# A change to a kernel

A Trainium2 kernel in raw Bass. Each change is traced through the code before it is run; then its result is given, and at the end why.

## The inputs

From the reference program:

~~~python
D_MODEL = 1024
BATCH = 1
SEQ = 128
DEPTH = 1
DEC_BATCH = 1
DEC_SEQ = 512
PAST_LEN = 128
GRID_W = 64
N_FOURIER_GROUPS = 4
FOURIER_GROUP_DIM = 128
D_FOURIER = N_FOURIER_GROUPS * FOURIER_GROUP_DIM
RWKV_HEAD_DIM = 64
D_RWKV = D_MODEL
N_RWKV_HEADS = D_RWKV // RWKV_HEAD_DIM
LORA_W = 64
LORA_A = 64
LORA_G = 128
N_DIR = 2
SHORT_CONV = 3
GN_EPS = 64e-5
N_EXPERTS = 16
CAPACITY_FACTOR = 2
D_EXPERT = 2048
LN_EPS = 1e-5
DEEPNORM_ALPHA = (2.0 * DEPTH) ** 0.25
DEEPNORM_BETA = (8.0 * DEPTH) ** -0.25
IN_WIDTHS = (D_FOURIER, 3 * D_RWKV, N_DIR * LORA_W, N_DIR * LORA_A, LORA_G, D_MODEL, D_MODEL)
D_IN = sum(IN_WIDTHS)
SPLIT_POINTS = tuple(sum(IN_WIDTHS[:i + 1]) for i in range(len(IN_WIDTHS) - 1))
kernel_name = "fnet_rwkv7_ec_moe_diffusion_step"
_drawn_inputs = setup_inputs
def setup_inputs(seed: int = 0) -> dict:
    key = jax.random.key(seed)
    ks = iter(jax.random.split(key, 40))
    nrm = lambda shape, s: jax.random.normal(next(ks), shape, jnp.float32) * s
    D, R, H, N, E, L = D_MODEL, D_RWKV, N_RWKV_HEADS, RWKV_HEAD_DIM, N_EXPERTS, DEPTH
    conv_center = jnp.zeros((SHORT_CONV, 1), jnp.float32).at[SHORT_CONV // 2].set(1.0)
    return {
        "x_prompt": nrm((BATCH, SEQ, D), 1.0),
        "x_sample": nrm((DEC_BATCH, DEC_SEQ, D), 1.0),
        "state_fwd": nrm((DEC_BATCH, L, H, N, N), 0.5),
        "state_bwd": nrm((DEC_BATCH, L, H, N, N), 0.5),
        "c": nrm((DEC_BATCH, D), 1.0),
        "c_ctx": nrm((D,), 1.0),
        "w_ada": nrm((L, D, 6 * D), 0.5 * D ** -0.5),
        "b_ada": nrm((L, 6 * D), 0.02),
        "w_in": nrm((L, D, D_IN), D ** -0.5),
        "conv_w": conv_center + nrm((L, SHORT_CONV, 3 * R), 0.2),
        "w_decay0": jax.random.uniform(next(ks), (L, N_DIR, R), jnp.float32, -6.0, -1.0),
        "w_decay_up": nrm((L, N_DIR, LORA_W, R), 0.1 * LORA_W ** -0.5),
        "a0": nrm((L, N_DIR, R), 0.1),
        "a_up": nrm((L, N_DIR, LORA_A, R), 0.1 * LORA_A ** -0.5),
        "g_up": nrm((L, LORA_G, R), LORA_G ** -0.5),
        "k_k": 0.85 + nrm((L, R), 0.05),
        "k_a": 1.0 + nrm((L, R), 0.05),
        "r_k": nrm((L, H, N), 0.1),
        "gn_g": 1.0 + nrm((L, R), 0.05),
        "gn_b": nrm((L, R), 0.02),
        "w_fo": nrm((L, D_FOURIER, D), D_FOURIER ** -0.5),
        "w_ro": nrm((L, R, D), R ** -0.5),
        "w_out": nrm((L, D, D), DEEPNORM_BETA * D ** -0.5),
        "ln1_g": 1.0 + nrm((L, D), 0.05),
        "ln1_b": nrm((L, D), 0.02),
        "w_router": nrm((L, D, E), D ** -0.5),
        "w_e1": nrm((L, E, D, D_EXPERT), D ** -0.5),
        "w_e3": nrm((L, E, D, D_EXPERT), D ** -0.5),
        "w_e2": nrm((L, E, D_EXPERT, D), DEEPNORM_BETA * D_EXPERT ** -0.5),
        "ln2_g": 1.0 + nrm((L, D), 0.05),
        "ln2_b": nrm((L, D), 0.02),
    }
def setup_inputs(seed=0):
    import zlib
    import numpy as np
    out = dict(_drawn_inputs(seed))
    spreads = {}
    factors = {'state_fwd': 8.0,
     'state_bwd': 8.0,
     'w_decay_up': 7.616,
     'gn_g': 27.6,
     'gn_b': 64.0,
     'ln1_b': 2.833,
     'ln2_b': 2.772}
    for name, (base, spread) in spreads.items():
        noise = np.random.default_rng([zlib.crc32(name.encode()), seed]).standard_normal(out[name].shape)
        drawn = base * np.exp(spread * noise) if base else spread * noise
        out[name] = __import__('jax').numpy.asarray(drawn.astype(out[name].dtype))
    for name, factor in factors.items():
        out[name] = (out[name] * factor).astype(out[name].dtype)
    return out
~~~

## The kernel

This version passes the check below. Parts that the changes do not touch are left out, as marked.

~~~python
from contextlib import ExitStack
import numpy as np
import concourse.bass as bass
from concourse import mybir
F32, F32R, BF16 = mybir.dt.float32, mybir.dt.float32r, mybir.dt.bfloat16
ALU = mybir.AluOpType
ACT = mybir.ActivationFunctionType
P = 128
DM = 1024
KD = DM // P
LAT, CTX = 512, 128
TOK = LAT + CTX
NT = TOK // P
CT = NT - 1
HD = 64
# ... lines 16 to 21 left out
CAP = CAP_L + CAP_C
FQ = 4
FW = DE // FQ
# ... lines 25 to 60 left out
def front_phase(nc, d, ident, x, lora):
# ... lines 62 to 64 left out
    GROUPS = [(0, FG), (COL_LORA, 3)] + [(COL_RKV + n * DM, KD) for n in range(3)] + [(COL_GATE + n * DM, KD) for n in range(2)]
# ... lines 66 to 74 left out
    with ExitStack() as ctx:
        sb = lambda n, s, dt=F32: ctx.enter_context(nc.sbuf_tensor(n, s, dt))
        sem = lambda n: ctx.enter_context(nc.semaphore(n))
# ... lines 78 to 113 left out
        s_z, s_zs, s_f, s_fs, s_fo = sem("s_dft1_mm"), sem("s_dft1_sb"), sem("s_dft2_mm"), sem("s_dft2_sb"), sem("s_dft_out")
# ... lines 115 to 260 left out
        def _(pe):
# ... lines 262 to 293 left out
            def dft1(g):
# ... lines 295 to 299 left out
                last.then_inc(s_z, 1)
            def dft2(g):
                pe.wait_ge(s_zs, g + 1)
# ... lines 303 to 344 left out
        def _(act):
            def high(ch):
# ... lines 347 to 350 left out
                act.activation(w_hi[ch % 2][:, :, 0:n * P], raw[ch % 3][:, :, 0:n * P], ACT.Copy).then_inc(s_hi, 1)
# ... lines 352 to 355 left out
            for k in range(KD):
# ... lines 357 to 362 left out
                act.activation(h_hi[:, k, :], h_raw[:, k, :], ACT.Copy).then_inc(s_hhi, 1)
            high(1)
            for c in range(T_ALL):
# ... lines 366 to 368 left out
                if T_LORA <= c < T_RKV:
                    n = c - T_LORA
                    act.activation(split(lora[n][:, :]), tile_of(c), (ACT.Tanh, ACT.Copy, ACT.Sigmoid)[n]).then_inc(s_bya, 1)
                if c >= T_RKV:
# ... lines 373 to 375 left out
                    if c < T_GATE:
                        col = 3 * KD + n
                        act.activation(split(ob[q][:, :]), tile_of(c), ACT.Copy, scale=conv[:, col:col + 1]).then_inc(s_mid, 1)
                    else:
                        act.activation(split(ob[q][:, :]), tile_of(c), ACT.Sigmoid).then_inc(s_bya, 1)
                if c + 1 == END[ch] and ch + 2 < NCH:
                    high(ch + 2)
                if c + 1 in DFT2_AT:
                    g = DFT2_AT[c + 1]
                    act.wait_ge(s_z, g + 1)
                    if g >= 2:
                        act.wait_ge(s_f, g - 1)
                    act.activation(z[:, g % 2, 0:CT, :], wide[2][:, :].rearrange("p (t n) -> p t n", t=CT), ACT.Copy)
                    act.activation(z[:, g % 2, CT, :], wide[3][:, 0:2 * P], ACT.Copy)
                    act.drain().then_inc(s_zs, 1)
def scan_phase(nc, d, ident, lora, spare):
    NG, NPROB = NT, 4
    ORDER = [0, 3, 1, 2, 4]
    POS = {g: n for n, g in enumerate(ORDER)}
    GROUPS, CHUNKS, BANKS = ((0, 2), (2, 4), (4, 5)), (slice(0, 4, 3), slice(1, 3, 1), slice(4, 5, 1)), ((0, 1), (2, 3), (4, 5))
    TOP = LEVELS - 1
    steps = [(b, l) for l in range(1, LEVELS) for b in range(len(GROUPS))]
    NS, NGR = len(steps), len(GROUPS)
    ND = sum(l < TOP for _, l in steps)
    dcount = np.cumsum([l < TOP for _, l in steps]).tolist()
    HALVES = (slice(0, HD), slice(HD, P))
# ... lines 402 to 407 stand in the diff
    CHAIN = [CT, 0, 1, 2, 3]
    with ExitStack() as ctx:
        sb = lambda n, s, dt=F32: ctx.enter_context(nc.sbuf_tensor(n, s, dt))
        sem = lambda n: ctx.enter_context(nc.semaphore(n))
        par, cur = sb("par", [P, NPAR, KD]), [sb(f"par_cur{n}", [P, NPAR]) for n in range(2)]
        headones, eps = sb("headones_sb", [P, P]), sb("eps_sb", [P, 2])
        causal, levels = sb("causal_sb", [P, 2, 3, P], BF16), sb("levels_sb", [P, TOP, 2, HD], BF16)
        level0, eye = sb("level0_sb", [P, 2, HD], BF16), sb("eye_sb", [P, HD])
        one = sb("one_sb", [P, 1])
        w_dec, w_rate, w_g = sb("w_dec", [P, P]), sb("w_rate", [P, P]), sb("w_g", [P, P])
        rkv, kk = sb("rkv_T", [P, 3, TOK]), sb("kk_T", [P, TOK])
        r, k, v_ = [rkv[:, n, :] for n in range(3)]
        bonus = [sb(f"bonus{n}", [P, TOK]) for n in range(2)]
        sg = [sb(f"sg{n}", [P, TOK]) for n in range(2)]
        rate = [sb(f"rate{n}", [P, TOK]) for n in range(2)]
        G, e1, e2 = sb("G_T", [P, TOK]), sb("e1_T", [P, TOK]), sb("e2_T", [P, TOK])
        AR = [[sb(f"AR{m}{n}", [P, NT, 2, P]) for n in range(2)] for m in range(2)]
        K = [sb(f"K{n}", [P, TOK]) for n in range(2)]
        B = [sb(f"B{n}", [P, TOK]) for n in range(2)]
        Kt = [[sb(f"Kt{m}{n}", [P, NT, P]) for n in range(2)] for m in range(2)]
        Bt = [[sb(f"Bt{m}{n}", [P, NT, P]) for n in range(2)] for m in range(2)]
        Vt = [sb(f"Vt{m}", [P, NT, P]) for m in range(2)]
        half, eT = sb("half_total", [P, 2, NT]), [sb(f"exp_total{m}", [P, 2, 2, NT]) for m in range(2)]
        NRR = sb("NRR", [P, NG * NPROB, 3, P])
# ... lines 432 to 438 stand in the diff
        Sctx, Sfirst, Xs = [[sb(f"{x}{n}", [P, P]) for n in range(2)] for x in ("Sctx", "Sfirst", "Xs")]
        state_out = sb("state_out", [P, 2, P])
        F = [ctx.enter_context(nc.psum_tensor(f"ps_scan{n}", [P, 1024], F32)) for n in range(4)]
        bank = lambda n: F[n // 2][:, n % 2 * 512:(n % 2 + 1) * 512]
        b_z, b_dt = (lambda b: bank(BANKS[b][0])), (lambda b: bank(BANKS[b][1]))
        b_pair = lambda p: bank((0, 2, 1, 3)[p % 4])
        b_m = lambda h: bank(4 + h)
        b_chain = lambda dr, c: bank((4 if c == CT else 2) + dr)
        wide_of = lambda t, b: t[:, GROUPS[b][0]:GROUPS[b][1], :, :]
        ps_of = lambda bk, b, n=NPROB: bk[:, 0:(GROUPS[b][1] - GROUPS[b][0]) * n * HD].rearrange("p (c q n) -> p c q n", q=n, n=HD)
        U = lambda dr, c: M[:, c, 2 * dr, :]
        Sp = lambda dr, c: Sfirst[dr][:, :] if c == latent(dr, 0) else M[:, c, 2 * dr + 1, :]
        wide = ((0, LAT), (LAT, TOK))
        s_const, s_masks, s_parps, s_clear = sem("s_scan_const"), sem("s_masks"), sem("s_par_ps"), sem("s_states_clear")
        s_rkv, s_wup, s_wg, s_stin = sem("s_rkv"), sem("s_w_up"), sem("s_w_g"), sem("s_state_in")
        s_turn, s_kk, s_pe_turn = sem("s_turn"), sem("s_kk"), sem("s_pe_turn")
        s_cur, s_job, s_free = sem("s_par_cur"), sem("s_front_mm"), sem("s_front_read")
        s_sig, s_sq, s_rt = sem("s_sigmoids"), sem("s_k_squared"), sem("s_norm_root")
        s_G, s_e, s_eu, s_kb, s_bon = (sem("s_G"), sem("s_exp"), sem("s_exp_used"), sem("s_kb"),
                                               sem("s_bonus_in"))
        s_front = sem("s_front_done")
        s_a, s_am, s_m, s_ms = sem("s_pair_mm"), sem("s_pair_sb"), sem("s_m_mm"), sem("s_m_sb")
        s_tt0, s_ti, s_mo, s_full = sem("s_tt_start"), sem("s_t_start"), sem("s_m_off"), sem("s_tt_full")
        s_z, s_zs, s_dtt, s_dt, s_tt, s_t = (sem("s_z_mm"), sem("s_z_sb"), sem("s_dtt_mm"), sem("s_dt_mm"), sem("s_tt"),
                                             sem("s_t"))
        s_sp, s_x, s_xs, s_u, s_us, s_sn, s_s = (sem("s_state_scaled"), sem("s_x_mm"), sem("s_x_sb"), sem("s_u_mm"),
# ... lines 465 to 467 left out
        s_mu, s_yc, s_ysq, s_g, s_gs, s_var, s_vare, s_std, s_yg, s_ygo = (
            sem("s_mean_mm"), sem("s_y_centred"), sem("s_y_sq"), sem("s_g_mm"), sem("s_g_sb"), sem("s_var_mm"),
            sem("s_var_eps"), sem("s_std"), sem("s_yg"), sem("s_yg_out"))
        block = ctx.enter_context(nc.Block())
        rows = [("w_decay0", 0, 16), ("a0", 16, 16), ("k_k", 32, 8), ("k_a", 40, 8), ("r_k", 48, 8), ("gn_g", 56, 8), ("gn_b", 64, 8)]
        par_rows = Z[:, 0, 0:2, :].rearrange("p q n -> p (q n)")
# ... lines 474 to 484 left out
        def _(sp):
# ... lines 486 to 500 left out
            def load_rkv(i, first=False):
                if not first:
                    await_(s_front, i)
                sp.dma_start(rkv[:, :, :], d["rkv"][bass.ds(i, 1), :, :, :].rearrange("a n p t -> p (a n) t")).then_inc(s_rkv, 16)
            def loads(i, first=False):
                if not first:
# ... lines 507 to 521 left out
            def store_tile(i):
                await_(s_yg, i + 1)
                sp.dma_start(d["yg"][:, bass.ds(i, 1), :].rearrange("p a n -> p (a n)"), y).then_inc(s_ygo, 16)
# ... lines 525 to 550 left out
            sp.wait_ge(s_ygo, 16 * KD + 16)
        @block.gpsimd
        def _(g_):
# ... lines 554 to 562 left out
            def body(i, m, first, last):
                def tt_start(n):
                    g_.wait_ge(s_ms, i * NG + n + 1)
# ... lines 566 to 569 left out
                def t_start(b):
# ... lines 571 to 574 left out
                    flat = wide_of(T, b).rearrange("p c q n -> p (c q) n")
                    g_.tensor_tensor(flat, flat, eye[:, :].unsqueeze(1).broadcast_to([P, (GROUPS[b][1] - GROUPS[b][0]) * NPROB, HD]), ALU.add).then_inc(s_ti, 1)
                def m_off(n):
                    b, l = steps[n]
                    if l > 1:
                        g_.wait_ge(s_z, i * NS + n - NGR + 1)
# ... lines 581 to 584 left out
                for b in range(NGR):
# ... lines 586 to 588 left out
                for b in range(NGR):
                    t_start(b)
                for n in range(NGR, ND):
# ... lines 592 to 594 left out
        def _(act):
            chunks = lambda t: t.rearrange("p (t n) -> p t n", t=NT)
            ps = F[3][:, 0:TOK]
            def front(n, i, m):
                c = cur[m]
                done = lambda j: act.wait_ge(s_job, NJ * i + JOBS.index(j) + 1)
                if n in (J_DEC0, J_DEC1, J_RATE0, J_RATE1):
# ... lines 602 to 606 left out
                    act.activation(dst[:, :], ps, ACT.Sigmoid, bias=c[:, col:col + 1]).then_inc(s_free, 1)
# ... lines 608 to 611 left out
                if n == J_NORM:
                    done(n)
                    act.activation(e2[:, :], ps, ACT.Ln, bias=eps[:, 0:1]).then_inc(s_free, 1)
                    act.drain()
                    act.activation(e2[:, :], e2[:, :], ACT.Exp, scale=-0.5).then_inc(s_rt, 1)
                if n == J_VT:
                    done(n)
                    act.activation(Vt[m][:, :, :], chunks(ps), ACT.Copy).then_inc(s_free, 1)
                if n == J_ST:
                    done(n)
                    act.activation(S[m][0][:, :], ps[:, 0:P], ACT.Copy)
                    act.activation(S[m][1][:, :], ps[:, P:2 * P], ACT.Copy).then_inc(s_free, 1)
                if n in (J_KT0, J_BT0, J_KT1, J_BT1):
                    done(n)
                    dst = {J_KT0: Kt[m][0], J_BT0: Bt[m][0], J_KT1: Kt[m][1], J_BT1: Bt[m][1]}[n]
                    act.activation(dst[:, :, :], chunks(ps), ACT.Copy).then_inc(s_free, 1)
                for at, dr, which in ((J_RATE1, 0, (0, 1)), (J_VT, 0, (2,)), (J_BT0, 1, (0, 1)), (J_NONE1, 1, (2,))):
                    if n != at:
                        continue
                    if which[0] == 0:
                        act.wait_ge(s_G, 2 * i + dr + 1)
                        act.activation(eT[m][:, dr, 0, :], half[:, dr, :], ACT.Exp, scale=-DECAY)
                        act.activation(eT[m][:, dr, 1, :], half[:, dr, :], ACT.Exp, scale=-2 * DECAY)
                    exps = ((G, -DECAY), (sg[0], -DECAY), (G, DECAY)) if dr == 0 else ((sg[1], DECAY), (G, DECAY), (sg[1], -DECAY))
                    for q in which:
                        src, scale = exps[q]
                        e = 3 * dr + q
                        if e == 1:
                            act.wait_ge(s_kk, i + 1)
                        if e >= 2:
                            act.wait_ge(s_eu, 6 * i + e - 1)
                        act.activation((e1, e2)[e % 2][:, :], src[:, :], ACT.Exp, scale=scale).then_inc(s_e, 1)
            def norm(n, i):
                if n == 0:
                    act.wait_ge(s_yc, i + 1)
                    act.activation(e2[:, :], y, ACT.Square).then_inc(s_ysq, 1)
                if n == 1:
                    act.wait_ge(s_var, i + 1)
                    act.activation(e2[:, :], ps, ACT.Ln, bias=eps[:, 1:2], scale=1.0 / HD).then_inc(s_vare, 1)
                    act.drain()
# ... lines 652 to 658 stand in the diff
                    if kind == "X":
                        act.wait_ge(s_x, i * 2 * NT + 2 * CHAIN.index(n) + dr + 1)
                        if CHAIN.index(n):
                            act.wait_ge(s_u, i * 2 * NT + 2 * CHAIN.index(n) - 1 + dr)
                        act.activation(Xs[dr][:, :], b_chain(dr, c)[:, 0:P], ACT.Copy).then_inc(s_xs, 1)
                    if kind == "U":
                        act.wait_ge(s_u, i * 2 * NT + 2 * CHAIN.index(n) + dr + 1)
                        act.activation(U(dr, c), b_chain(dr, c)[:, P:2 * P], ACT.Copy).then_inc(s_us, 1)
            def body(i, m, first, last):
                for n, g in enumerate(ORDER):
                    act.wait_ge(s_m, i * NG + n + 1)
                    for h in range(2):
                        act.activation(TD[:, n, h::2, :], b_m(h)[:, 3 * HD:5 * HD].rearrange("p (e n) -> p e n", e=2), ACT.Copy)
                        ins = act.activation(Mq[:, g, :, h, :], b_m(h)[:, 0:3 * HD].rearrange("p (e n) -> p e n", e=3), ACT.Copy)
                    ins.then_inc(s_ms, 1)
                    if not first:
# ... lines 675 to 686 stand in the diff
                            act.wait_ge(s_dtt, i * NS + NGR * rd + b + 1)
                            for dr, hs in enumerate(HALVES):
                                ins = act.activation(TT[hs, CHUNKS[b], 2 * dr:2 * dr + 2, HALVES[1 - dr]], ps_of(b_z(b), b, 2)[hs], ACT.Copy)
                            ins.then_inc(s_full, 1)
# ... lines 691 to 696 stand in the diff
                act.wait_ge(s_sout, 64 * i + 64)
                act.activation(state_out[:, :, :], bank(5)[:, 0:2 * P].rearrange("p (e n) -> p e n", e=2), ACT.Copy).then_inc(s_sos, 1)
            for n in range(NSLOT):
                front(n, 0, 0)
            tiles(act, body)
            for n in range(NG):
                norm(n, KD - 1)
        @block.tensor
        def _(pe):
            pe.wait_ge(s_const, 16 * N_CONST)
            pe.transpose(F[0][:, 0:72], par_rows[0:72, :], ident[0:72, 0:72]).then_inc(s_parps, 1)
            def front(n, i, m):
                if n not in JOBS:
                    return
                pe.wait_ge(s_free, NJ * i + JOBS.index(n) + 1)
                if n in (J_DEC0, J_DEC1, J_RATE0, J_RATE1):
                    w, x = (w_dec, lora[0]) if n in (J_DEC0, J_DEC1) else (w_rate, lora[1])
                    a = LORA * (n in (J_DEC1, J_RATE1))
                    pe.wait_ge(s_wup, 32 * i + 32)
                    for c0, c1 in wide:
                        last = pe.matmul(F[3][:, c0:c1], w[a:a + LORA, :], x[a:a + LORA, c0:c1], start=True, stop=True)
                if n == J_NORM:
                    pe.wait_ge(s_sq, i + 1)
                    for c0, c1 in wide:
# ... lines 721 to 738 left out
            def norm(n, i, fronts):
                if n == 0:
                    pe.wait_ge(s_free, NJ * fronts + 1)
                    pe.wait_ge(s_ys, i + 1)
                    for c0, c1 in wide:
                        last = pe.matmul(F[3][:, c0:c1], headones[:, :], y[:, c0:c1], start=True, stop=True)
                    last.then_inc(s_mu, 1)
                if n == 1:
                    pe.wait_ge(s_yc, i + 1)
                    pe.wait_ge(s_ysq, i + 1)
                    for c0, c1 in wide:
                        last = pe.matmul(F[3][:, c0:c1], headones[:, :], e2[:, c0:c1], start=True, stop=True)
                    last.then_inc(s_var, 1)
                if n == 2:
                    pe.wait_ge(s_vare, i + 1)
                    pe.wait_ge(s_wg, 16 * i + 16)
                    for c0, c1 in wide:
                        last = pe.matmul(F[3][:, c0:c1], w_g[:, :], lora[2][:, c0:c1], start=True, stop=True)
                    last.then_inc(s_g, 1)
            def pair_products(i, m, n):
                g = ORDER[n]
                for dr in range(2):
                    for h in range(2):
                        p = NPROB * n + 2 * dr + h
                        hs = slice(h * HD, (h + 1) * HD)
                        out = b_pair(p)
                        if p >= 4:
                            pe.wait_ge(s_am, i * NG * NPROB + p - 3)
                        pe.matmul(out[:, 0:2 * P], K[dr][hs, g * P:(g + 1) * P], AR[m][dr][hs, g, :, :], start=True, stop=True)
                        pe.matmul(out[:, 2 * P:3 * P], B[dr][hs, g * P:(g + 1) * P], AR[m][dr][hs, g, 1, :], start=True, stop=True).then_inc(s_a, 1)
                if n >= 1:
                    pe.wait_ge(s_ms, i * NG + n)
                pe.sem_inc(s_pe_turn, 1)
                at = lambda x: slice(g * P + x * HD, g * P + (x + 1) * HD)
                for dr in range(2):
                    for x, xs in enumerate(HALVES):
                        for h, hs in enumerate(HALVES):
                            pe.matmul(b_m(h)[xs, dr * HD:(dr + 1) * HD], AR[m][dr][hs, g, 0, xs], B[dr][hs, at(x)], start=True, stop=True)
                    for h, hs in enumerate(HALVES):
                        pe.matmul(b_m(h)[HALVES[1 - dr], 2 * HD:3 * HD], AR[m][dr][hs, g, 0, HALVES[1 - dr]], B[dr][hs, at(dr)], start=True, stop=True)
                for dr in range(2):
                    for x, xs in enumerate(HALVES):
                        for h, hs in enumerate(HALVES):
                            last = pe.matmul(b_m(h)[xs, (3 + dr) * HD:(4 + dr) * HD], B[dr][hs, at(x)], AR[m][dr][hs, g, 0, xs], start=True, stop=True)
                last.then_inc(s_m, 1)
            def z_step(i, n):
                b, l = steps[n]
                if l < TOP:
                    pe.wait_ge(s_mo, i * ND + n + 1)
                if l == 1:
                    pe.wait_ge(s_tt0, i * NG + GROUPS[b][1])
                else:
                    pe.wait_ge(s_tt, i * ND + n - NGR + 1)
                pe.sem_inc(s_pe_turn, 1)
                for c, p in enumerate(range(*GROUPS[b])):
                    if l < TOP:
                        for q in range(NPROB):
                            for hs in HALVES:
                                last = pe.matmul(ps_of(b_z(b), b)[hs, c, q, :], Mo[hs, p, q, :], TD[hs, p, q, :], start=True, stop=True)
                    else:
                        g = ORDER[p]
                        for h in range(2):
                            for dr, hs in enumerate(HALVES):
                                os_ = HALVES[1 - dr]
                                last = pe.matmul(ps_of(b_z(b), b, 2)[hs, c, h, :], Mq[os_, g, 2, h, :], TT[os_, g, 2 * dr + h, os_], start=True, stop=True)
                last.then_inc(s_z, 1)
            def t_step(i, n):
                b, l = steps[n]
                pe.wait_ge(s_zs, i * NS + n + 1)
                if l == 1:
                    pe.wait_ge(s_ti, i * NGR + b + 1)
                else:
                    pe.wait_ge(s_t, i * ND + n - NGR + 1)
                pe.sem_inc(s_pe_turn, 1)
                for c, p in enumerate(range(*GROUPS[b])):
                    if l == TOP:
                        for h in range(2):
                            for dr, hs in enumerate(HALVES):
                                last = pe.matmul(ps_of(b_z(b), b, 2)[hs, c, h, :], T[hs, p, 2 * dr + h, :], Z[hs, p, h, :], start=True, stop=True)
                    else:
                        for q in range(NPROB):
                            for hs in HALVES:
                                last = pe.matmul(ps_of(b_z(b), b)[hs, c, q, :], T[hs, p, q, :], Z[hs, p, q, :], start=True, stop=True)
                last.then_inc(s_dtt, 1)
                if l < TOP:
                    for c, p in enumerate(range(*GROUPS[b])):
                        for q in range(NPROB):
                            for hs in HALVES:
                                last = pe.matmul(ps_of(b_dt(b), b)[hs, c, q, :], Z[hs, p, q, :], T[hs, p, q, :], start=True, stop=True)
                    last.then_inc(s_dt, 1)
            def part(i, m, n, kind):
                at, k = i * 2 * NT + 2 * CHAIN.index(n), CHAIN.index(n) - 1
                for dr in range(2):
                    c = latent(dr, n) if n < CT else CT
                    p0 = NPROB * POS[c] + 2 * dr
                    X, Ups, Sps = [b_chain(dr, c)[:, a * P:(a + 1) * P] for a in range(3)]
                    if kind == "X":
                        if c != CT:
                            pe.wait_ge(s_sp, i * 2 * CT + 2 * n + dr + 1)
                        for h in range(2):
                            cs = slice(h * HD, (h + 1) * HD)
                            last = pe.matmul(X[:, cs], NRR[:, p0 + h, 0, :], Vt[m][:, c, cs], start=(c == CT or h == 0), stop=(c == CT),
                                             skip_group_check=True)
                        if c != CT:
                            last = pe.matmul(X, AR[m][dr][:, c, 0, :], Sp(dr, c), start=False, stop=True, skip_group_check=True)
                        last.then_inc(s_x, 1)
                    if kind == "U":
                        pe.wait_ge(s_xs, at + dr + 1)
                        for h in range(2):
                            cs = slice(h * HD, (h + 1) * HD)
                            last = pe.matmul(Ups[:, cs], TT[:, c, 2 * dr + h, :], Xs[dr][:, cs], start=True, stop=True)
# ... lines 850 to 857 stand in the diff
                    for h in range(2):
                        p, cs = NPROB * POS[c] + 2 * dr + h, slice(h * HD, (h + 1) * HD)
                        pe.matmul(Y[cs, :], U(dr, c)[:, cs], NRR[:, p, 2, :], start=(dr == 0), stop=False, skip_group_check=True)
                        last = pe.matmul(Y[cs, :], Vt[m][:, c, cs], NRR[:, p, 1, :], start=False, stop=(c == CT and dr == 1),
                                         skip_group_check=True)
                if c != CT:
                    for dr in range(2):
                        last = pe.matmul(Y, Sp(dr, c), AR[m][dr][:, c, 1, :], start=False, stop=(dr == 1), skip_group_check=True)
                return last
            def body(i, m, first, last):
                pe.wait_ge(s_front, i + 1)
                if not first:
                    pe.wait_ge(s_sos, i)
                for n in range(NG):
                    pair_products(i, m, n)
                    if not first:
                        norm(n, i - 1, i + 1)
                pe.wait_ge(s_am, i * NG * NPROB + NG * NPROB)
                pe.wait_ge(s_ms, i * NG + NG)
# ... lines 877 to 885 stand in the diff
                pe.wait_ge(s_full, i * NGR + NGR)
                part(i, m, CT, "X")
                part(i, m, 0, "X")
                part(i, m, CT, "U")
                part(i, m, 0, "U")
                part(i, m, CT, "S")
                part(i, m, 0, "S")
                output(m, CT)
                part(i, m, 1, "X")
                part(i, m, 1, "U")
                part(i, m, 1, "S")
                part(i, m, 2, "X")
                part(i, m, 2, "U")
                part(i, m, 2, "S")
                output(m, 1)
                part(i, m, 3, "X")
                output(m, 2)
                part(i, m, 3, "U")
                pe.wait_ge(s_us, i * 2 * NT + 2 * NT)
                output(m, 0)
                output(m, 3).then_inc(s_y, 1)
                pe.wait_ge(s_s, 2 * i + 2)
                for dr in range(2):
                    last_ = pe.transpose(bank(5)[:, dr * P:(dr + 1) * P], Sctx[dr][:, :], ident[:, :])
                last_.then_inc(s_so, 1)
            pe.wait_ge(s_masks, 1)
            for n in range(NSLOT):
                front(n, 0, 0)
            tiles(pe, body)
            for n in range(NG):
                norm(n, KD - 1, KD)
        @block.vector
        def _(v):
            chunks = lambda t: t[:, :].rearrange("p (t n) -> p t n", t=NT)
            ps = F[3]
# ... lines 921 to 930 left out
            v.sem_inc(s_ygo, 16)
# ... lines 932 to 946 left out
            def keys(i, m, dr):
                v.wait_ge(s_sig, 4 * i + 3 + dr)
                v.tensor_scalar(B[dr][:, :], rate[dr][:, :], -1.0, cur[m][:, C_KA:C_KA + 1], ALU.add, ALU.mult)
                v.tensor_tensor(rate[dr][:, :], kk[:, :], rate[dr][:, :], ALU.mult)
                v.drain()
                v.scalar_tensor_tensor(K[dr][:, :], B[dr][:, :], 1.0, k, ALU.add, ALU.mult)
                v.drain()
                if dr == 0:
                    v.tensor_copy(bonus[m][:, :], K[0][:, :])
                else:
                    v.tensor_tensor(bonus[m][:, :], bonus[m][:, :], K[1][:, :], ALU.add)
            def operands(i, m, dr, which):
                for n in which:
                    e = (e1, e2)[(3 * dr + n) % 2]
                    v.wait_ge(s_e, 6 * i + 3 * dr + n + 1)
                    if n == 0:
                        ins = v.tensor_tensor(AR[m][dr][:, :, 1, :], r.rearrange("p (t n) -> p t n", t=NT), chunks(e), ALU.mult)
                    elif n == 1:
                        ins = v.scalar_tensor_tensor(AR[m][dr][:, :, 0, :], chunks(kk), -1.0, chunks(e), ALU.mult, ALU.mult)
                    else:
                        v.tensor_tensor(K[dr][:, :], K[dr][:, :], e[:, :], ALU.mult)
                        ins = v.tensor_tensor(B[dr][:, :], rate[dr][:, :], e[:, :], ALU.mult)
                    ins.then_inc(s_eu, 1)
                if which[-1] == 2:
# ... lines 971 to 976 stand in the diff
                    decays(i, 0, 1)
                if n == J_DEC1:
                    v.wait_ge(s_rkv, 16 * i + 16)
                    v.wait_ge(s_rt, i + 1)
                    v.scalar_tensor_tensor(kk[:, :], k, cur[m][:, C_KK:C_KK + 1], e2[:, :], ALU.mult, ALU.mult)
                    v.drain().then_inc(s_kk, 1)
                if n == J_RATE0:
                    keys(i, m, 0)
                if n == J_RATE1:
                    operands(i, m, 0, (0, 1))
                if n == J_VT:
                    operands(i, m, 0, (2,))
                if n == J_ST:
                    decays(i, 1, 0)
                if n == J_KT0:
                    decays(i, 1, 1)
                if n == J_BT0:
                    keys(i, m, 1)
                if n == J_NONE0:
                    operands(i, m, 1, (0, 1))
                if n == J_NONE1:
                    operands(i, m, 1, (2,))
                    v.scalar_tensor_tensor(bonus[m][:, :], bonus[m][:, :], cur[m][:, C_RK:C_RK + 1], r, ALU.mult, ALU.mult).then_inc(s_bon, 1)
                if n == J_BONUS:
                    v.wait_ge(s_job, NJ * i + NJ)
                    v.tensor_tensor(bonus[m][:, :], ps[:, 0:TOK], v_, ALU.mult).then_inc(s_free, 1)
                    v.drain().then_inc(s_front, 1)
            def norm(n, i, m):
# ... lines 1005 to 1021 stand in the diff
                    for h in range(2):
                        p = NPROB * n + 2 * dr + h
                        src = b_pair(p)
                        v.wait_ge(s_a, i * NG * NPROB + p + 1)
                        v.tensor_tensor(NRR[:, p, :, :], src[:, 0:3 * P].rearrange("p (a n) -> p a n", a=3), causal[:, dr, :, :], ALU.mult).then_inc(s_am, 1)
            def scaled_state(m, dr, n):
                c = latent(dr, n)
                v.tensor_scalar(Sp(dr, c), S[m][dr][:, :], eT[m][:, dr, 0, c:c + 1], None, ALU.mult).then_inc(s_sp, 1)
                v.tensor_scalar(S[m][dr][:, :], S[m][dr][:, :], eT[m][:, dr, 1, c:c + 1], None, ALU.mult)
            def state(i, m, n):
                for dr in range(2):
                    c = latent(dr, n) if n < CT else CT
                    v.drain()
                    v.wait_ge(s_sn, i * 2 * CT + 2 * CHAIN.index(n) + dr + 1)
                    for h in range(2):
                        hs = slice(h * HD, (h + 1) * HD)
                        src, e = b_chain(dr, c)[hs, 2 * P + h * HD:2 * P + (h + 1) * HD], eT[m][hs, dr, 0, c:c + 1]
                        if c == CT:
                            ins = v.tensor_scalar(Sctx[dr][hs, hs], src, e, None, ALU.mult)
                        else:
                            v.scalar_tensor_tensor(S[m][dr][hs, hs], src, e, S[m][dr][hs, hs], ALU.mult, ALU.add)
                    if c == CT:
                        ins.then_inc(s_s, 1)
                    else:
                        v.drain()
                        scaled_state(m, dr, n + 1)
            def body(i, m, first, last):
                for n in range(NG):
                    masks(i, n)
                    if not first:
                        norm(n, i - 1, 1 - m)
                for dr in range(2):
# ... lines 1054 to 1059 stand in the diff
                        if rd < TOP - 1:
                            v.wait_ge(s_dtt, i * NS + n + 1)
                            if rd < TOP - 2:
                                v.tensor_tensor(wide_of(TD, b), wide_of(TD, b), ps_of(b_z(b), b), ALU.add).then_inc(s_tt, 1)
                            else:
                                for hs in HALVES:
                                    ins = v.tensor_tensor(TT[hs, CHUNKS[b], :, hs], wide_of(TD, b)[hs], ps_of(b_z(b), b)[hs], ALU.add)
                                ins.then_inc(s_tt, 1)
                            v.wait_ge(s_dt, i * ND + n + 1)
                            v.tensor_tensor(wide_of(T, b), wide_of(T, b), ps_of(b_dt(b), b), ALU.add).then_inc(s_t, 1)
                for n in CHAIN[:-1]:
                    state(i, m, n)
# ... lines 1072 to 1078 stand in the diff
    SETS = (slice(0, CT), slice(CT, NT))
    with ExitStack() as ctx:
        sb = lambda n, s: ctx.enter_context(nc.sbuf_tensor(n, s, F32))
        sem = lambda n: ctx.enter_context(nc.semaphore(n))
        fT, ygT = sb("fourierT", [P, FG, TOK]), sb("ygT", [P, KD, TOK])
        PARTS = ((FG, fT), (KD, ygT))
        w = [[sb(f"w_merge{j}_{n}", [P, kt, P]) for n, (kt, _) in enumerate(PARTS)] for j in range(2)]
        w_out = sb("w_out_sb", [P, KD, DM])
        mT = sb("mergedT", [P, KD, TOK])
        gate = [sb(f"gate_sb{j}", [P, 2, TOK]) for j in range(2)]
        h2 = sb("h2_sb", [P, NT, DM])
        g1b = [sb(f"gate1_{j}", [P, DM]) for j in range(2)]
        sc2 = [sb(f"scale2_{j}", [P, DM]) for j in range(2)]
        sh2 = [sb(f"shift2_{j}", [P, DM]) for j in range(2)]
        lng, lnb = sb("ln1_g_sb", [P, DM]), sb("ln1_b_sb", [P, DM])
        stats, mv = sb("ln1_stats", [P, 2, 6]), sb("ln1_mv", [P, NT, 4])
        w_r = sb("w_router_sb", [P, KD, NE])
        sm, logit = sb("softmax_stats", [P, 3, NT]), sb("logit_sb", [P, NT, NE])
        h2T = [w[j][1] for j in range(2)]
        work, mask, pos, ones = [sb(n, [NE, TOK]) for n in ("top_work", "top_mask", "top_pos", "top_ones")]
        top8 = sb("top8", [NE, 8])
        F = [ctx.enter_context(nc.psum_tensor(f"ps_merge{n}", [P, 1024], F32)) for n in range(4)]
        s_w, s_wo, s_vec, s_x = [sem("s_w_merge0"), sem("s_w_merge1")], sem("s_w_out"), sem("s_vec"), sem("s_x_again")
        s_mm, s_mt, s_gate = sem("s_merge_mm"), sem("s_mergedT"), [sem("s_gate_sb0"), sem("s_gate_sb1")]
        s_o, s_osb, s_st, s_sd, s_x1 = sem("s_out_mm"), sem("s_mix_added"), sem("s_ln1_var"), sem("s_ln1_std"), sem("s_x1")
# ... lines 1104 to 1146 left out
        def _(act):
            def turned(t):
# ... lines 1149 to 1151 left out
                act.activation(h2T[t % 2][:, :, :], F[0][:, :].rearrange("p (k n) -> p k n", k=KD), ACT.Copy).then_inc(s_h2s, 1)
# ... lines 1153 to 1310 left out
def expert_phase(nc, d, ident, affT, posT, spare):
# ... lines 1312 to 1314 left out
    with ExitStack() as ctx:
        sb = lambda n, s, dt=F32: ctx.enter_context(nc.sbuf_tensor(n, s, dt))
        sem = lambda n: ctx.enter_context(nc.semaphore(n))
# ... lines 1318 to 1331 left out
        hs = [sb(f"hidden{j}", [CAP, FW]) for j in range(2)]
# ... lines 1333 to 1359 left out
        def _(sp):
# ... lines 1361 to 1369 left out
            def body(i, first, last):
                for s in range(NST):
# ... lines 1372 to 1375 left out
                    if not (first and s == 0) and not (last and s == NST - 1):
# ... lines 1377 to 1392 left out
        def _(act):
            def high(w, i, s):
# ... lines 1395 to 1397 left out
                act.activation(high_of[w][:, :, :], raw[w][s % 2][:, :, :], ACT.Copy).then_inc(s_hi[w], 1)
            def gated(i, j):
# ... lines 1400 to 1402 left out
                act.activation(ye[j][:, DM:DM + 2], gt[j][:, :], ACT.Copy)
                act.activation(ye[j][:, 0:DM], psY[0:CAP, :], ACT.Copy, scale=gt[j][:, 0:1]).then_inc(s_ye, 1)
            def body(i, first, last):
                for s in range(NST):
# ... lines 1407 to 1411 left out
                    act.activation(hs[s % 2][:, :], psH[s % 2][0:CAP, 0:FW], ACT.Sigmoid).then_inc(s_sg, 1)
                    if more:
                        high(W3, i, s + 1)
                    if s == 0 and not first:
# ... lines 1416 to 1420 left out
                    act.activation(hT[0][:, :, :], psT[:, 0:FK * CAP].rearrange("p (f c) -> p f c", c=CAP), ACT.Copy).then_inc(s_hth, 1)
# ... lines 1422 to 1426 left out
        def _(g_):
# ... lines 1428 to 1444 left out
            def body(i, first, last):
                if not first:
# ... lines 1447 to 1457 left out
        def _(pe):
# ... lines 1459 to 1477 left out
            def split_product(out, x, w, k, ks, first, last_):
                pe.matmul(out, x[0][:, k, :], w[0][:, k, ks], start=first, stop=False, skip_group_check=True)
# ... lines 1480 to 1493 left out
            def turn(i, s):
                pe.wait_ge(s_hh, NST * i + s + 3)
                pe.wait_ge(s_ht, NST * i + s + 1)
                for f in range(FK):
                    last = pe.transpose(psT[:, f * CAP:(f + 1) * CAP], hs[s % 2][:, f * P:(f + 1) * P], ident[0:CAP, 0:CAP])
# ... lines 1499 to 1509 left out
            def body(i, first, last):
                for s in range(NST):
                    before = (i, s - 1) if s else None if first else (i - 1, NST - 1)
# ... lines 1513 to 1531 left out
        def _(v):
# ... lines 1533 to 1560 left out
            def body(i, first, last):
                for s in range(NST):
# ... lines 1563 to 1571 left out
                    v.tensor_tensor(hs[s % 2][:, :], hs[s % 2][:, :], psH[s % 2][0:CAP, 0:FW], ALU.mult)
                    v.drain()
                    v.tensor_tensor(hs[s % 2][:, :], hs[s % 2][:, :], psH[s % 2][0:CAP, FW:2 * FW], ALU.mult).then_inc(s_hh, 1)
# ... lines 1575 to 1600 left out
def combine_phase(nc, d, lng, lnb):
    EPS = LN_EPS / (ALPHA * ALPHA)
    ASIDE = (1, 3)
    with ExitStack() as ctx:
        sb = lambda n, s, dt=F32: ctx.enter_context(nc.sbuf_tensor(n, s, dt))
        sem = lambda n: ctx.enter_context(nc.semaphore(n))
# ... lines 1607 to 1622 left out
        def _(act):
            for t in range(NT):
                act.wait_ge(s_st, t + 1)
                act.activation(mv[:, t, 2:3], mv[:, t, 2:3], ACT.Sqrt).then_inc(s_sd, 1)
                if t in ASIDE:
                    act.wait_ge(s_rs, t + 1)
                    act.activation(x[:, t, :], x[:, t, :], ACT.Copy, scale=mv[:, t, 3:4]).then_inc(s_sc, 1)
# ... lines 1630 to 1650 left out
def layer(nc, d):
    sb = lambda ctx, n, s: ctx.enter_context(nc.sbuf_tensor(n, s, F32))
    with ExitStack() as whole:
        ident = sb(whole, "ident_sb", [P, P])
        affT, posT = sb(whole, "affT", [P, NT, NE]), sb(whole, "posT", [P, NT, NE])
        with ExitStack() as mixer:
            x1 = sb(mixer, "x1", [P, NT, DM])
            with ExitStack() as lo:
                lora = [sb(lo, f"lora{n}", [P, TOK]) for n in range(3)]
                first = nc.free_semaphores[0]
                front_phase(nc, d, ident, x1, lora)
                nc.sync.sem_clear(range(first, nc.free_semaphores[0]))
# ... lines 1663 to 1694 left out
~~~

## The check

Each version is built for the chip and then run in the instruction-level simulator with its race detector on. The run must end, and the outputs must be finite and agree with the reference within bounds. A version can fail by a data race, a semaphore race, a deadlock, NaN or inf, wrong values, a read of memory that it has not written, or a refusal by the build. The simulator fills memory that was never written with NaN and refuses most reads of bytes that still belong to an earlier tile.

## Change 1, to the kernel above

~~~diff
--- before.py
+++ after.py
@@ -402,6 +402,7 @@
     PER_ROUND = 3
     (J_DEC0, J_NORM, J_DEC1, J_RATE0, J_RATE1, J_VT, J_ST, J_KT0, J_BT0, J_NONE0, J_NONE1, J_KT1, J_BT1, J_BONUS) = range(14)
     NSLOT = J_BONUS + 1
+    N_BONUS, N_GATE = 5, 6
     JOBS = [n for n in range(NSLOT) if n not in (J_NONE0, J_NONE1)]
     NJ = len(JOBS)
     latent = lambda dr, n: n if dr == 0 else CT - 1 - n
@@ -432,7 +433,7 @@
         TT, M = [spare[:, n * NG * NPROB * P:(n + 1) * NG * NPROB * P].rearrange("p (g q n) -> p g q n", g=NG, q=NPROB)
                  for n in range(2)]
         T, Z, Mo, TD = [sb(n, [P, NG, NPROB, HD]) for n in ("T", "Z", "Mo", "TT_diag")]
-        y = Z[:, :, :, :].rearrange("p c q n -> p (c q n)")[:, TOK:2 * TOK]
+        y, gT = sb("y_T", [P, TOK])[:, :], sb("output_gate", [P, TOK])
         Mq = M.rearrange("p g q n -> p g (q n)")[:, :, 0:3 * 2 * HD].rearrange("p g (e h n) -> p g e h n", e=3, h=2)
         state_in = [sb(f"state_in{n}", [P, P]) for n in range(2)]
         S = [[sb(f"S{m}{n}", [P, P]) for n in range(2)] for m in range(2)]
@@ -652,7 +653,7 @@
                     act.activation(e2[:, :], e2[:, :], ACT.Exp, scale=-0.5).then_inc(s_std, 1)
                 if n == 2:
                     act.wait_ge(s_g, i + 1)
-                    act.activation(e1[:, :], ps, ACT.Copy).then_inc(s_gs, 1)
+                    act.activation(gT[:, :], ps, ACT.Copy).then_inc(s_gs, 1)
             def part(i, n, kind):
                 for dr in range(2):
                     c = latent(dr, n) if n < CT else CT
@@ -675,12 +676,14 @@
                         norm(n, i - 1)
                 for rd in range(TOP):
                     nq = NPROB if rd < TOP - 1 else 2
+                    def evict(b):
+                        act.wait_ge(s_z, i * NS + NGR * rd + b + 1)
+                        act.activation(wide_of(Z, b)[:, :, 0:nq, :], ps_of(b_z(b), b, nq), ACT.Copy).then_inc(s_zs, 1)
+                    evict(0)
+                    evict(1)
                     for b in range(NGR):
-                        act.wait_ge(s_z, i * NS + NGR * rd + b + 1)
-                        if rd == 0 and b == 1:
-                            act.wait_ge(s_ygo, 16 * i + 16)
-                        act.activation(wide_of(Z, b)[:, :, 0:nq, :], ps_of(b_z(b), b, nq), ACT.Copy).then_inc(s_zs, 1)
-                    for b in range(NGR):
+                        if b == 1:
+                            evict(2)
                         if not last and PER_ROUND * rd + b < NSLOT:
                             front(PER_ROUND * rd + b, i + 1, 1 - m)
                         if rd == TOP - 1:
@@ -691,6 +694,7 @@
                 for n in CHAIN:
                     part(i, n, "X")
                     part(i, n, "U")
+                act.wait_ge(s_ygo, 16 * i + 16)
                 act.wait_ge(s_y, i + 1)
                 act.activation(y, F[0][:, 0:TOK], ACT.Copy).then_inc(s_ys, 1)
                 act.wait_ge(s_so, i + 1)
@@ -850,8 +854,10 @@
                         last.then_inc(s_u, 1)
                     if kind == "S":
                         pe.wait_ge(s_us, at + dr + 1)
-                        pe.matmul(Sps, Bt[m][dr][:, c, :], U(dr, c), start=True, stop=False)
-                        pe.matmul(Sps, Kt[m][dr][:, c, :], Vt[m][:, c, :], start=False, stop=True).then_inc(s_sn, 1)
+                        for w, x in ((Bt[m][dr], U(dr, c)), (Kt[m][dr], Vt[m][:, c, :])):
+                            for hs in HALVES:
+                                last = pe.matmul(Sps[hs, hs], w[:, c, hs], x[:, hs], start=(w is Bt[m][dr]), stop=(w is Kt[m][dr]))
+                        last.then_inc(s_sn, 1)
             def output(m, c):
                 Y = F[0][:, c * P:(c + 1) * P]
                 for dr in range(2):
@@ -877,9 +883,11 @@
                 if not first:
                     pe.wait_ge(s_gs, i)
                 for rd in range(TOP):
+                    z_step(i, NGR * rd)
+                    z_step(i, NGR * rd + 1)
                     for b in range(NGR):
-                        z_step(i, NGR * rd + b)
-                    for b in range(NGR):
+                        if b == 1:
+                            z_step(i, NGR * rd + 2)
                         if not last and PER_ROUND * rd + b < NSLOT:
                             front(PER_ROUND * rd + b, i + 1, 1 - m)
                         t_step(i, NGR * rd + b)
@@ -971,6 +979,7 @@
                     v.drain().then_inc(s_kb, 1)
             def front(n, i, m):
                 if n == J_DEC0:
+                    v.drain()
                     v.tensor_copy(cur[m][:, :], par[:, :, bass.ds(i, 1)].rearrange("p n a -> p (n a)")).then_inc(s_cur, 1)
                     decays(i, 0, 0)
                 if n == J_NORM:
@@ -1005,17 +1014,19 @@
                 if n == 0:
                     v.wait_ge(s_mu, i + 1)
                     v.scalar_tensor_tensor(y, ps[:, 0:TOK], -1.0 / HD, y, ALU.mult, ALU.add).then_inc(s_yc, 1)
-                if n == 2:
+                if n == 3:
                     v.wait_ge(s_std, i + 1)
                     v.tensor_tensor(y, y, e2[:, :], ALU.mult)
+                if n == 4:
                     v.drain()
                     v.tensor_scalar(y, y, cur[m][:, C_GNG:C_GNG + 1], cur[m][:, C_GNB:C_GNB + 1], ALU.mult, ALU.add)
+                if n == N_BONUS:
                     v.drain()
                     v.tensor_tensor(y, y, bonus[m][:, :], ALU.add)
-                if n == 3:
+                if n == N_GATE:
                     v.drain()
                     v.wait_ge(s_gs, i + 1)
-                    v.tensor_tensor(y, y, e1[:, :], ALU.mult).then_inc(s_yg, 1)
+                    v.tensor_tensor(y, y, gT[:, :], ALU.mult).then_inc(s_yg, 1)
             def masks(i, n):
                 g = ORDER[n]
                 for dr in range(2):
@@ -1054,6 +1065,8 @@
                     scaled_state(m, dr, 0)
                 for rd in range(TOP):
                     for b in range(NGR):
+                        if not first and PER_ROUND * rd + b in (2, NSLOT):
+                            norm(N_BONUS if rd == 0 else N_GATE, i - 1, 1 - m)
                         if not last and PER_ROUND * rd + b < NSLOT:
                             front(PER_ROUND * rd + b, i + 1, 1 - m)
                         n = NGR * rd + b
@@ -1072,7 +1085,7 @@
             for n in range(NSLOT):
                 front(n, 0, 0)
             tiles(v, body)
-            for n in range(NG):
+            for n in range(N_GATE + 1):
                 norm(n, KD - 1, 1)
 def merge_phase(nc, d, ident, x1, affT, posT):
     G1, SH2, SC2 = 2 * DM, 3 * DM, 4 * DM
~~~

### Trace

1. The hunks, in order.
- Constants: `N_BONUS, N_GATE = 5, 6`.
- Buffers: `y` leaves Z and becomes its own tile `y_T` [128, 640] F32; new `gT` [128, 640] F32. Together 5120 B per partition.
- ScalarE norm n == 2 writes `gT` instead of `e1`.
- ScalarE rounds: evictions 0 and 1 first, then at b == 1 eviction 2 before front; the wait on `s_ygo` goes from round 0, b 1.
- ScalarE tail: `s_ygo >= 16*i+16` before the `y` evacuation.
- TensorE "S": two 128-wide matmuls become four 64x64 diagonal blocks into `Sps`.
- TensorE rounds: `z_step` 0, 1, then 2 at b == 1.
- VectorE front J_DEC0: a drain. VectorE norm is split over n = 0, 3, 4, 5, 6. Rounds: `norm(N_BONUS)` at slot 2 and `norm(N_GATE)` at slot NSLOT = 15. Epilogue runs range(7).

2. Space. The growth is 5120 B against about 208 KiB. The base total needs left-out lines (such as `spare` and LEVELS), so the total cannot be formed. The listed tiles: NRR 20*3*128*4 = 30720; T, Z, Mo, TD 5*4*64*4 = 5120 each, 20480; AR 4 x 5120 = 20480; Kt and Bt 8 x 2560 = 20480; Vt 5120; rkv 7680; kk, bonus, sg, rate, G, e1, e2, K, B: 14 x 2560 = 35840 or less; lora 7680; x1 20480; spare 2*5*4*128*4 = 20480. These come to about 189 KB, and small tiles (w_dec, w_rate, w_g, headones, ident, states, Xs, masks, par) add roughly 14 KB, plus 5 KB new: about 208,000 B of about 212,800. This is close enough to add in bytes in the next step.

3. Bytes per partition. ident 512; affT and posT 5*16*4 = 320 each, 640; x1 20480; lora 7680; spare, if exactly TT and M, 20480 (it may itself alias x1 or be separate: its allocation is left out). Subtotal 49792.
Scan tiles: par 7*8*4 or somewhat more, about 288; cur 72; headones 512; eps 8; causal 2*3*128*2 = 1536; levels TOP*2*64*2 with TOP = 5 (LEVELS 6 for 64-wide blocks, NSLOT 15 = 3*5) 1280; level0 256; eye 256; one 4; three weights 1536; rkv 7680; kk 2560; bonus, sg, rate 15360; G, e1, e2 7680; AR 20480; K, B 10240; Kt, Bt 20480; Vt 5120; half 40; eT 160; NRR 30720; T, Z, Mo, TD 20480; y and gT 5120; state_in 1024; S 2048; Sctx, Sfirst, Xs 3072; state_out 1024.
Running sum: 288+72+512+8+1536+1280+256+256+4+1536 = 5748; +7680 = 13428; +2560 = 15988; +15360 = 31348; +7680 = 39028; +20480 = 59508; +10240 = 69748; +20480 = 90228; +5120 = 95348; +200 = 95548; +30720 = 126268; +20480 = 146748; +5120 = 151868; +7168 = 159036.
With 49792: 208828 B against about 212,800, about 4.0 KB free. In step 2 the AR count was right: 4 tiles of 5*2*128*4 = 5120. If `spare` views x1 there is far more room. The tiles fit by this count, with the left-out allocations as the residue.

4. Old `y` slice: columns 640 to 1280 of Z, so Z groups 2.5 on. Does any left-out reader address Z as `y`? Store uses the name `y`; `par_rows` uses Z[:, 0, 0:2]. The name follows the new tile. First write of `y`: the ScalarE Copy of F[0][:, 0:TOK], before any norm. `gT` is written by norm 2 before N_GATE reads after `s_gs`.

5. The `s_ygo` wait. `v.sem_inc(s_ygo, 16)` seeds 16, so i = 0 passes; i = 1 needs 32, i.e. store 0 complete. Store 0 waits `s_yg >= 1`, given by N_GATE at tile 1, slot 15. Does slot 15 occur? `PER_ROUND * rd + b` has maximum 3*4+2 = 14 if TOP = 5, so 15 would never be reached and VectorE would never emit it.

6. TOP from the code: CAP aside, `levels_sb` is [P, TOP, 2, HD], `steps` run l = 1..LEVELS-1, so TOP steps per b. Rounds combine off-diagonal blocks of doubling size within 128 columns: `level0` handles size 2, and the last level (l == TOP) joins the 64 halves with Mq. A 128 chunk has log2(128) = 7 levels, l = 0..6, so LEVELS = 7 and TOP = 6. At l = 1..5 blocks go from 2 to 64, which completes HD = 64; l = 6 joins the halves. Therefore step 3's TOP = 5 was wrong: levels is 6*2*64*2 = 1536, 256 B more, total 209084 B, still about 3,700 B free. Slots run to 3*5+2 = 17, so 15 is rd = 5, b = 0. Fronts fill slots 0 to 14, and rd 5 has none. The gate is emitted.

7. Hang check across tiles: TensorE `norm(2, i-1)` waits and supplies `s_g`; ScalarE emits norms 0..4 in its ORDER loop; VectorE norm 0, 3, 4 lie in the same loop (n < NG = 5), 5 at rd 0 b 2, 6 at rd 5 b 0. VectorE norm n = 3 waits `s_std`, produced by ScalarE norm 1. ScalarE norm 1 needs `s_var`, needing TensorE norm 1 after `s_yc` and `s_ysq`. VectorE masks for n = 2, 3 precede norm 3 and need only pair products, which need `s_am`, `s_ms`. ScalarE at n = 1 needs `s_m` of its pair; no cycle.

8. `bonus[1-m]` is read at tile i by N_BONUS in slot 2. Who overwrites it? `front(.., i+1, 1-m)` writes bonus[1-m] in keys(dr 0), at J_RATE0 = slot 3. Slot 2 comes first: the `norm` precedes front(2). `cur[1-m]` is rewritten at J_DEC0, slot 0, by `v.tensor_copy`; its last reader is norm 4, a VectorE instruction before the new drain, so read and write are ordered. Bonus read then write at slot 3: keys waits for `s_sig` and runs a scalar op, tensor_tensor and `v.drain()` before the bonus copy, closing the WAR.

9. N_BONUS: `v.drain()` separates it from norm 4's `y` write. N_GATE: drain precedes the `y` read. `s_gs >= i+1` for the tile before. Store after `s_yg`; then `y` rewritten after `s_ygo`. The increment attaches to the multiply itself.

10. SP order: could store_tile(i-1) now sit before loads that front slots need? Its await now fires only at rd 5, later than the earlier norm n == 3. If SP issued the store before `loads(i+1)`, front slots 0..14 would wait on `s_wup`/`s_rkv`, while VectorE reaches slot 15 only after them: a cycle. SP's body is left out (525 to 550). `load_rkv(i)` awaits `s_front >= i`; both are functions with order unseen. It is not touched by the diff.

11. `e1` and `gT`: TensorE keeps `s_gs >= i`. `gT` rewritten at tile i+1's norm 2; the prior N_GATE read precedes through `s_yg`, store, `s_ygo`, ScalarE wait in the tail of tile i. Closed. `e2` in norm 3 is read before front J_NORM: ScalarE writes e2 at slot 1 after `done`, which requires TensorE after `s_sq`; that comes from work in left-out lines. If `s_sq` is not from VectorE: TensorE J_NORM also waits `s_free`, and it follows z_steps needing `s_tt0` on gpsimd. ScalarE J_NORM follows t-work; t_step at slot 0 precedes. J_DEC0 on VectorE increments `s_cur`, after the drain, after norm 3's read; ScalarE's J_DEC0 uses `c` of that `cur`. That is what the drain serves.

12. Reordered z_step 2: b_z(2) is bank 4, b_dt(2) bank 5; groups 0 and 1 use banks 0 to 3. TensorE order: z0, z1, [front 0] t0, z2, front 1, t1, front 2, t2. Waits for z2: `s_tt`/`s_mo` from round rd-1, VectorE slots done in order; `m_off` for group 2 needs only `s_z` of n - NGR. VectorE at slot b = 0 needs `s_dtt` of t0, which needs `s_zs` 1 from evict(0), first on ScalarE. Counters: `s_z` reaches NGR*rd+1, 2, 3 in order and `s_zs` likewise; unchanged order. ScalarE evict(2) precedes front 1; TensorE z2 precedes front 1. ScalarE front 0 comes before evict 2, TensorE front 0 before z2: consistent.
At rd = TOP-1 ScalarE at b = 0 waits `s_dtt` of t0, then writes TT; then evict(2), needing z2, which TensorE issues after t0. No cycle. z2 at rd 5 reads TT of group 2, waiting `s_tt >= ND*i + 17 - 3 + 1` = 15: VectorE has run rd 4, b 2. VectorE at rd 5 b 0 then runs N_GATE only. Fine.

13. Z without `y`: evict(1) in round 0 overwrites Z with no `s_ygo` wait; `y` is elsewhere, so nothing is lost. Z reuse against t_step: evict(b) at rd+1 follows `s_z`, which follows `t_step(b)` on TensorE, and MATMULs complete in program order.

14. "S" blocks: `Sps[hs, hs]` with K = 128, w[:, c, hs] 64 columns, x[:, hs]; outputs start at partition 0 or 64, legal. Readers in `state` take only the diagonal blocks `[hs, 2*P + h*HD ...]`. Order: Bt h0 start, Bt h1 start, Kt h0, Kt h1. The first_mm clears cover one bank on the quadrants written, 0-1 and 2-3, so h1's start spares h0. They also clear bits of X and Ups in that bank, already finished groups at "S", as the full-width start did before. `w is Bt[m][dr]` is identity on the stored tile in a list, so True for the first pair. Python variable `x` and `w` shadow nothing used later in `part`. Same-column-tile row use is full 128, not different row tiles.

15. Does `s_y` use F[0] collide with z of next tile? `pe.wait_ge(s_ys...)` in norm 0 and ScalarE program order; bank 0 is first rewritten by pair_products of the next tile, after `s_sos`, which ScalarE increments after the `y` copy. The moved `s_ygo` wait only delays that. For it, store i-1 needs N_GATE at tile i, before chain work on VectorE; no dependence on `s_ys` of tile i.

16. Epilogue: VectorE range(7) covers 0, 3, 4, 5, 6 with m = 1 = parity of tile 7. ScalarE and TensorE run 0..4, giving `s_g`, `s_gs`. Final `sp.wait_ge(s_ygo, 16*KD+16)` counts eight stores plus the seed.

17. Weighing. The riskiest new accesses are the late `bonus[1-m]` and `cur[1-m]` reads, closed by slot 2 before J_RATE0 and by the new `v.drain()`. Residues are the SP order of store against loads and the space total, both in lines left out; no printed line shows a fault. The forecast is that the version passes.

Verdict before the run: it passes the check (chance of passing: 77 in 100).

### Result

The version passed the check. It also gave the right result on a Trainium2 chip.

## Why change 1 passed

A near version failed with a data race:

~~~text
RaceCondition: Single-core race (core 0)
WRITE(par_cur0) without proper synchronization with prior op READ(par_cur0) which is DVE instruction #412, but this WRITE is only synchronized with DVE instructions through #411.
Prior Instruction I-10498 : DVE TensorScalarPtr out=[dt.float32@y_T_set:[[640, 128], [1, 640]]] in=[dt.float32@y_T_set:[[640, 128], [1, 640]], dt.float32@par_cur0_set+7:[[9, 128], [1, 1]], dt.float32@par_cur0_set+8:[[9, 128], [1, 1]]] op0=AluOpType.mult reverse0=False op1=AluOpType.add reverse1=False apply_transpose=False is_tensor_scalar_addr=False is_scalar_tensor_tensor=False is_tensor_tensor_scan=False negate_second_output=False 
[cut]
~~~

From that version to this one:

~~~diff
--- before.py
+++ after.py
@@ -980,4 +980,5 @@
             def front(n, i, m):
                 if n == J_DEC0:
+                    v.drain()
                     v.tensor_copy(cur[m][:, :], par[:, :, bass.ds(i, 1)].rearrange("p n a -> p (n a)")).then_inc(s_cur, 1)
                     decays(i, 0, 0)
~~~

The easiest place to break was `cur[1-m]`. The split moved `v.tensor_scalar(y, y, cur[m][:, C_GNG:C_GNG + 1], cur[m][:, C_GNB:C_GNB + 1], ...)` to n == 4, the last norm of the pair loop. After it come only the `scaled_state` multiplies, then slot 0 of `front`, whose `v.tensor_copy(cur[m][:, :], ...)` overwrites that parity's parameters.

In the kernel before, the same read stood at n == 2, and a `v.drain()` followed inside norm 2 and another at n == 3, so both covered it before J_DEC0.

The near version lacks only the new `v.drain()` at J_DEC0. Its message names the pair: the read is I-10498, `y_T` with `par_cur0` columns 7 and 8, DVE #412; the write of `par_cur0` is synchronized only through #411. So the checker does not take Vector queue order as ordering this read before this write, a rule that comes from the message. The Trainium skill shows unsafe same-engine reads after writes on the Vector engine, and chip harm in the near version is not run.

`bonus` is safe: N_BONUS runs at slot 2, and `keys` drains before its copy at J_RATE0.

The trace in hindsight. Step 8 decided it: norm 4 is the last reader of `cur[1-m]` and the new drain orders it before the copy.

Step 11 is false in "That is what the drain serves", said of norm 3's read of `e2`. Norm 4's own opening `v.drain()` already covers that read; the run shows that the new drain orders norm 4's read of `par_cur0`.

Step 5's maximum of 14 and step 3's TOP = 5 were corrected in step 6; the recount gives 209,084 B.

Steps 1, 3, 5, 6, 7, 10 and 12 take `NSLOT` as 15, or place the gate by that number, and this is false. `J_BONUS` is the last of `range(14)`, so it is 13 and `NSLOT = J_BONUS + 1` is 14. The fronts fill slots 0 to 13, and `norm(N_GATE, ...)` is emitted at slot 14, which is rd = 4, b = 2. That slot is reached with TOP = 5 as well as with TOP = 6, so the conclusion that the gate is emitted stands.

Steps 2, 3 and 6 rest on left-out shapes, step 10 on the left-out order of stores and loads. The pass settles for this version that it fits and that the store order does not deadlock.

To carry over. When a split or move of work makes a read of a double-buffered tile the last one before that tile's refill on the same Vector queue, check that a drain, or a wait that covers the read, still stands between the read and the refill, since the race checker does not accept queue order for it.
